# A change to a kernel

A Trainium2 kernel in raw Bass. Each change is traced through the code before it is run; then its result is given, and at the end why.

## The inputs

From the reference program:

~~~python
D_MODEL = 1024
BATCH = 1
SEQ = 1024
DEPTH = 1
GRID_W = 64
CTX_LEN = 256
EPS = 1e-6
ROPE_THETA = 10000.0
Q_BLOCK = 128
BRANCH_WIDTH = D_MODEL // 2
N_BRANCH = 3
DA_HEADS = 4
DA_V_DIM = BRANCH_WIDTH // DA_HEADS
DA_QK_DIM = DA_V_DIM // 2
POOL_WINDOWS = (2, 4, 8, 16)
POOL_GROUPS = 4
POOL_GROUP = BRANCH_WIDTH // POOL_GROUPS
WA_HEAD_DIM = 64
WA_HEADS = BRANCH_WIDTH // WA_HEAD_DIM
WA_KV_HEADS = 2
WA_GROUP = WA_HEADS // WA_KV_HEADS
WA_WINDOW = 128
WA_BLOCK = 128
D_FF = ((8 * D_MODEL + 3 * 256 - 1) // (3 * 256)) * 256
IN_SPLITS = (
    DA_HEADS * 2 * DA_QK_DIM,
    DA_HEADS * 2 * DA_QK_DIM,
    DA_HEADS * DA_V_DIM,
    BRANCH_WIDTH,
    WA_HEADS * WA_HEAD_DIM,
    WA_KV_HEADS * WA_HEAD_DIM,
    WA_KV_HEADS * WA_HEAD_DIM,
    N_BRANCH * D_MODEL,
)
kernel_name = 'hybrid_diffattn_pool_swa_adaln_block'
_drawn_inputs = setup_inputs
def setup_inputs(seed: int = 0) -> dict:
    key = jax.random.key(seed)
    ks = jax.random.split(key, 17)
    def nrm(k, shape, s):
        return jax.random.normal(k, shape, jnp.float32) * s
    return {
        'x': nrm(ks[0], (BATCH, SEQ, D_MODEL), 1.0),
        'c': nrm(ks[1], (BATCH, D_MODEL), 1.0),
        'ctx': nrm(ks[2], (BATCH, CTX_LEN, D_MODEL), 1.0),
        'c_ctx': nrm(ks[3], (D_MODEL,), 1.0),
        'w_ada': nrm(ks[4], (DEPTH, D_MODEL, 6 * D_MODEL), 0.5 * D_MODEL ** -0.5),
        'b_ada': nrm(ks[5], (DEPTH, 6 * D_MODEL), 0.02),
        'norm_g': 1.0 + nrm(ks[6], (DEPTH, 4, D_MODEL), 0.02),
        'w_in': nrm(ks[7], (DEPTH, D_MODEL, IN_WIDTH), D_MODEL ** -0.5),
        'da_lambda': nrm(ks[8], (DEPTH, 4, DA_QK_DIM), 0.1),
        'da_subln_g': 1.0 + nrm(ks[9], (DEPTH, DA_V_DIM), 0.02),
        'pool_w': nrm(ks[10], (DEPTH, POOL_GROUPS, POOL_GROUP, POOL_GROUP), POOL_GROUP ** -0.5),
        'pool_scale': 1.0 + nrm(ks[11], (DEPTH, BRANCH_WIDTH), 0.02),
        'wa_sink': nrm(ks[12], (DEPTH, WA_HEADS), 0.5),
        'w_branch': nrm(ks[13], (DEPTH, N_BRANCH, BRANCH_WIDTH, D_MODEL), BRANCH_WIDTH ** -0.5),
        'w_out': nrm(ks[14], (DEPTH, D_MODEL, D_MODEL), D_MODEL ** -0.5),
        'w_ffn_in': nrm(ks[15], (DEPTH, D_MODEL, 2 * D_FF), D_MODEL ** -0.5),
        'w_ffn_out': nrm(ks[16], (DEPTH, D_FF, D_MODEL), D_FF ** -0.5),
    }
def setup_inputs(seed=0):
    import zlib
    import numpy as np
    out = dict(_drawn_inputs(seed))
    spreads = {}
    factors = {'norm_g': 4.145, 'da_lambda': 5.024, 'da_subln_g': 8.0, 'pool_scale': 8.0, 'wa_sink': 8.0}
    for name, (base, spread) in spreads.items():
        noise = np.random.default_rng([zlib.crc32(name.encode()), seed]).standard_normal(out[name].shape)
        drawn = base * np.exp(spread * noise) if base else spread * noise
        out[name] = jnp.asarray(drawn.astype(out[name].dtype))
    for name, factor in factors.items():
        out[name] = (out[name] * factor).astype(out[name].dtype)
    return out
~~~

## The kernel

This version passes the check below. Parts that the changes do not touch are left out, as marked.

~~~python
import math
from contextlib import ExitStack
import numpy as np
import concourse.bass as bass
from concourse import mybir
F32 = mybir.dt.float32
F32R = mybir.dt.float32r
BF16 = mybir.dt.bfloat16
ALU = mybir.AluOpType
ACT = mybir.ActivationFunctionType
AX = mybir.AxisListType
P = 128
D = 1024
SEQ = 1024
CTX = 256
TOK = SEQ + CTX
KC = D // P
TL = SEQ // P
TT = TOK // P
HALF = 512
NH = SEQ // HALF
GRID_W = 64
# ... lines 23 to 40 left out
def parts_product(pe, out, stat, mov, first, last):
    (sh, sl), (mh, ml) = stat, mov
    pe.matmul(out, sh, mh, start=first, stop=False)
    pe.matmul(out, sh, ml, start=False, stop=False)
    return pe.matmul(out, sl, mh, start=False, stop=last)
class Chain:
    def __init__(self, eng, sem, base=0):
        self.eng, self.sem, self.base, self.n = eng, sem, base, 0
    def did(self, ins):
        ins.then_inc(self.sem, 1)
        self.n += 1
    def settle(self):
        self.eng.wait_ge(self.sem, self.base + self.n)
    def link(self, ins):
        self.did(ins)
        self.settle()
def prepare(nc, sem, banks, io, keep):
    h_hi, h_lo, ident, neg_lam, sub_g = keep["h_hi"], keep["h_lo"], keep["ident"], keep["neg_lam"], keep["sub_g"]
    AW = 256
    ADA, BUFS = 2 * D // AW, 4
    UN = [(c, k) for c in range(3) for k in range(KC)]
    with ExitStack() as ctx:
        sb = lambda n, s, d=F32: ctx.enter_context(nc.sbuf_tensor(n, s, d))
        xt = sb("xt", [P, TT, D])
        ada = [sb(f"ada{j}", [P, KC, AW]) for j in range(BUFS)]
        junk = sb("junk", [P, D])
        full = sb("full", [P, 4, HALF])
        row = sb("ada_row", [2, 2 * D])
        ROW_BANKS = 2 * D // HALF
        rows = keep["psum"][0:2, 4 * HALF:8 * HALF]
        cond = sb("cond", [P, 2, KC])
        econd = sb("econd", [P, 2, KC])
        silu = sb("silu", [P, KC, 2])
        ada_b = sb("ada_b", [P, 48])
        norm_g = sb("norm_g", [P, 4, KC])
        mod = sb("mod", [P, 2 * KC, 2])
        A = sb("A", [P, KC, 2])
        lamv = sb("lamv", [P, 4, HD])
        lamp = sb("lamp", [P, 2, HD])
        lamd = sb("lamd", [P, 4])
        ss = sb("ss", [P, TT])
        rs = sb("rs", [P, TT])
# ... lines 83 to 89 stand in the diff
        lam_dots, lam_exp = sem("pr_lam_dots"), sem("pr_lam_exp")
        CH = [range(0, 4), range(4, 8), range(8, 10)]
        block = ctx.enter_context(nc.Block())
        @block.sync
        def _(sp):
            for dst, src in ((cond, io["cT"]), (ada_b, io["b_adaT"]), (norm_g, io["norm_gT"]), (ident, io["ident"]),
                             (sub_g, io["sub_g"])):
                sp.dma_start(dst[:], src).then_inc(small_in, 16)
            sp.dma_start(lamv[:].rearrange("p a b -> p (a b)"),
                         io["da_lambda"].to_broadcast([P, 4 * HD])).then_inc(small_in, 16)
# ... lines 100 to 110 stand in the diff
            for j in range(2):
                sp.dma_start(keep["w_raw"][j][:], io["w_tok"][j]).then_inc(keep["w_in"][j], 16)
        @block.tensor
        def _(pe):
            pe.wait_ge(silu_ready, 1)
            for j in range(ADA):
                pe.wait_ge(ada_in[j % BUFS], 16 * (j // BUFS + 1))
                for k in range(KC):
# ... lines 119 to 152 stand in the diff
                    act.wait_ge(lo_ready[u % 2], u // 2 - 1)
                i = 1 if c == 2 else 0
                act.activation(full[:, u % 4, 0:w], banks[u % 4][:, 0:w], ACT.Identity, scale=A[:, k, i:i + 1],
                               bias=mod[:, k, i:i + 1]).then_inc(full_ready, 1)
        def low_part(eng, u, c, k):
            w, t0 = len(CH[c]) * P, CH[c][0] * P
            eng.wait_ge(hi_ready, u + 1)
            eng.tensor_tensor(h_lo[:, k, t0:t0 + w], full[:, u % 4, 0:w], h_hi[:, k, t0:t0 + w].bitcast(F32),
                              ALU.subtract).then_inc(lo_ready[u % 2], 1)
        @block.gpsimd
        def _(pool):
            for u, (c, k) in enumerate(UN):
                if u % 2:
                    low_part(pool, u, c, k)
        @block.vector
        def _(v):
            ch = Chain(v, dve)
            v.wait_ge(small_in, 96)
            v.wait_ge(e_ready, 1)
            ch.link(v.tensor_scalar(econd[:], econd[:], 1.0, None, ALU.add))
            ch.link(v.reciprocal(econd[:], econd[:]))
            v.tensor_tensor(silu[:].rearrange("p k c -> p c k"), cond[:], econd[:], ALU.mult).then_inc(silu_ready, 1)
            ch.link(v.tensor_tensor(keep["silu_x"][:], cond[:, 0, :], econd[:, 0, :], ALU.mult))
            for i in range(2):
                ins = v.tensor_tensor_reduce(out=lamp[:, i, :], in0=lamv[:, 2 * i, :], in1=lamv[:, 2 * i + 1, :],
                                             scale=1.0, scalar=0.0, op0=ALU.mult, op1=ALU.add,
                                             accum_out=lamd[:, i:i + 1])
            ins.then_inc(lam_dots, 1)
            v.wait_ge(lam_exp, 1)
# ... lines 182 to 199 stand in the diff
            ch.settle()
            for i in range(2):
# ... lines 202 to 207 stand in the diff
                if u % 2 == 0:
                    low_part(v, u, c, k)
def project(nc, sem, banks, io, keep):
    h_hi, h_lo, ident = keep["h_hi"], keep["h_lo"], keep["ident"]
    with ExitStack() as ctx:
        sb = lambda n, s, d=F32: ctx.enter_context(nc.sbuf_tensor(n, s, d))
        w_raw, w_in = keep["w_raw"], keep["w_in"]
        w_hi = [sb(f"w_hi{j}", [P, KC, GW], F32R) for j in range(2)]
        w_lo = [sb(f"w_lo{j}", [P, KC, GW], F32R) for j in range(2)]
        cosT, sinT = sb("cosT", [P, TL, HD]), sb("sinT", [P, TL, HD])
        raw = [sb(f"raw{j}", [P, GW]) for j in range(2)]
        rot = sb("rot", [P, UNITS, HD])
        swp = sb("swp", [P, UNITS, HD])
        cut = [sb(f"cut{j}", [P, UNITS, 2, HD], F32R) for j in range(2)]
        st = keep["st"]
        table_in = sem("pj_table_in")
# ... lines 224 to 232 left out
        def tiles(kind):
            return TL if kind == "q" else TT
        LOOP_KINDS, LAST_KINDS = ("kv", "kv"), ("kv", "q")
        LAST = 2
        def item(it, j, t):
            return (it * 2 + j) * TT + t
        def uses(it, j, t):
            return (it * 2 + j) * (TT // 2) + t // 2
# ... lines 241 to 269 left out
        def _(pe):
# ... lines 271 to 280 left out
            def turn_units(it, j, t, kind):
# ... lines 282 to 284 left out
                for u in range(units):
                    mm = pe.transpose(banks[4 + 2 * (t % 2) + u // 4][:, (u % 4) * P:(u % 4 + 1) * P],
                                      cut[t % 2][:, u, :, :].rearrange("p a d -> p (a d)").bitcast(F32), ident[:])
# ... lines 288 to 301 left out
        def _(act):
            def weight_hi(group, slot, k, landed):
                act.wait_ge(w_in[slot], landed)
                act.activation(w_hi[slot][:, k, :], w_raw[slot][:, k, :], ACT.Copy).then_inc(w_hi_ready, 1)
            def copy_units(it, j, t, kind):
# ... lines 307 to 311 left out
                ins = act.activation(st[t % 2][:, 0:n, :], banks[b][:, 0:n * P].rearrange("p (u n) -> p u n", n=P), ACT.Copy)
                if units > 4:
                    ins = act.activation(st[t % 2][:, 4:units, :],
                                         banks[b + 1][:, 0:(units - 4) * P].rearrange("p (u n) -> p u n", n=P), ACT.Copy)
                ins.then_inc(st_ready, 1)
            def turn(it, kinds, more):
                todo = [(j, t, kind) for j, kind in enumerate(kinds) for t in range(tiles(kind))]
                for i, (j, t, kind) in enumerate(todo):
# ... lines 320 to 323 left out
                    act.activation(raw[t % 2][:, col:GW], banks[(2 * j + t) % 4][:, col:GW], ACT.Copy).then_inc(raw_ready, 1)
                    if (j == 0 or more) and t < KC:
                        weight_hi(it * 2 + j + 1, 1 - j, t, 16 * (it + j + 1))
                    if j == 1 and not more and t < 2:
                        act.wait_ge(keep["f_in"][t], 16)
                        act.activation(keep["f_hi"][t][:], keep["f_raw"][t][:], ACT.Copy).then_inc(f_hi_ready, 1)
# ... lines 330 to 343 left out
        def weight_lo(eng, group, slot):
            for k in range(KC):
                eng.wait_ge(w_hi_ready, group * KC + k + 1)
                eng.tensor_tensor(w_lo[slot][:, k, :], w_raw[slot][:, k, :], w_hi[slot][:, k, :].bitcast(F32),
# ... lines 348 to 359 left out
        def _(v):
            def cut_tile(ch, it, j, t, kind):
                col, units, has_v = content(kind, t)
                src, c = raw[t % 2], cut[t % 2]
                v.wait_ge(raw_ready, item(it, j, t) + 1 + 4)
                v.wait_ge(turned, item(it, j, t) + 1)
                x = src[:, col:col + units * HD].rearrange("p (u d) -> p u d", d=HD)
# ... lines 367 to 379 left out
            OWN = 2 * (5 * TL + (TT - TL))
# ... lines 381 to 392 left out
def wide_product(pe, outs, stat, movs, first, last):
    sh, sl = stat
    for out, (mh, ml) in zip(outs, movs):
        pe.matmul(out, sh, mh, start=first, stop=False)
        pe.matmul(out, sh, ml, start=False, stop=False)
    for out, (mh, ml) in zip(outs, movs):
        mm = pe.matmul(out, sl, mh, start=False, stop=last)
    return mm
def features(nc, sem, banks, io, keep):
# ... lines 402 to 406 left out
    PAD = max(POOL_WINDOWS) // 2
# ... lines 408 to 410 left out
    with ExitStack() as ctx:
# ... lines 412 to 414 left out
        gst = [sb(f"gst{j}", [P, HALF]) for j in range(2)]
# ... lines 416 to 440 left out
        def _(sp):
            for dst, src in ((pw, io["pool_w"]), (pscale, io["pool_scaleT"]), (badaT, io["b_adaT"]), (ngT, io["norm_gT"])):
                sp.dma_start(dst[:], src).then_inc(small_in, 16)
# ... lines 444 to 450 left out
            def store_gate(f):
                for n in range(NH):
                    sp.wait_ge(gst_ready, (f - G) * NH + n + 1)
                    sp.dma_start(gates[f - G][:, n * HALF:(n + 1) * HALF], gst[n][:]).then_inc(gst_out[n], 16)
# ... lines 455 to 496 left out
        def _(pe):
            def tile(f, slot):
                pe.wait_ge(w_lo_ready, f + 1)
                pe.wait_ge(taken, f + 1)
                for k in range(KC):
                    mm = wide_product(pe, [banks[2 * slot + n][:, :] for n in range(NH)],
                                      (w_hi[slot][:, k, :], w_lo[slot][:, k, :]),
                                      [(h_hi[:, k, n * HALF:(n + 1) * HALF], h_lo[:, k, n * HALF:(n + 1) * HALF])
                                       for n in range(NH)], k == 0, k == KC - 1)
                mm.then_inc(acc_done, 1)
            def pool_tile(g):
# ... lines 508 to 512 left out
                wide_product(pe, [banks[4 + n][:, :] for n in range(NH)], (pw_hi[:, g, :], pw_lo[:, g, :]),
                             [(pl_hi[:, n * HALF:(n + 1) * HALF], pl_lo[:, n * HALF:(n + 1) * HALF])
# ... lines 515 to 526 left out
            def row_sums(i, first):
                for n in range(NH):
                    mm = pe.matmul(banks[first + n], ones[:], acc[:, 3 * i * D + n * HALF:3 * i * D + (n + 1) * HALF],
# ... lines 530 to 540 left out
        def _(act):
            def weight_hi(f, slot, landed):
                act.wait_ge(w_in[slot], landed)
                act.wait_ge(acc_done, f + 1)
                act.activation(w_hi[slot][:], w_raw[slot][:], ACT.Copy).then_inc(w_hi_ready, 1)
            def gate(f, slot):
                act.wait_ge(acc_done, f + 3)
                for n in range(NH):
                    act.wait_ge(gst_out[n], 16 * (f - G) + 16)
                    ins = act.activation(gst[n][:], banks[2 * slot + n][:, :], ACT.Sigmoid)
                    ins.then_inc(gst_ready, 1)
# ... lines 552 to 557 left out
            act.activation(pw_hi[:], pw[:], ACT.Copy).then_inc(pw_ready, 1)
            act.wait_ge(upad_clear, 1)
            for g in range(G):
# ... lines 561 to 563 left out
                act.activation(upad[:, PAD:PAD + SEQ], psum[:, 2 * HALF * (g % 2):2 * HALF * (g % 2 + 1)],
                               ACT.Copy).then_inc(u_ready, 1)
# ... lines 566 to 577 left out
        def weight_lo(eng, f, slot):
            eng.wait_ge(w_hi_ready, f + 1)
            eng.tensor_tensor(w_lo[slot][:], w_raw[slot][:], w_hi[slot][:].bitcast(F32), ALU.subtract).then_inc(w_lo_ready, 1)
# ... lines 581 to 586 left out
        def _(v):
# ... lines 588 to 597 left out
            def branch(g):
# ... lines 599 to 601 left out
                v.tensor_scalar(yb[:], psum[:, 4 * HALF:6 * HALF], pscale[:, g:g + 1], None, ALU.mult).then_inc(yb_ready, 1)
            for g, w in enumerate(POOL_WINDOWS):
                v.wait_ge(u_ready, g + 1)
                src, width, step, i = upad, SEQ + 2 * PAD, 1, 0
                while step < w:
                    dst = win[i]
                    ch.link(v.tensor_tensor(dst[:, 0:width - step], src[:, 0:width - step], src[:, step:width], ALU.add))
                    src, width, step, i = dst, width - step, 2 * step, 1 - i
                other = win[i]
                v.wait_ge(inv_in, 16 * (g + 1))
                ch.link(v.tensor_tensor(other[:, 0:SEQ], src[:, PAD - w // 2:PAD - w // 2 + SEQ], inv, ALU.mult))
# ... lines 613 to 621 left out
            with v.Fori(0, A_TURNS) as it:
                own = Chain(v, dve, it * (4 * (KC - 1)) + n0)
                for q in range(4):
# ... lines 625 to 627 left out
                    for k in range(1, KC):
                        ins = v.scalar_tensor_tensor(out=out, in0=piece[q % 2][:, k, :], scalar=silu_x[:, k:k + 1], in1=out,
                                                     op0=ALU.mult, op1=ALU.add)
                        if k < KC - 1:
                            own.link(ins)
                    ins.then_inc(piece_used, 1)
# ... lines 634 to 643 left out
            for i in range(2):
# ... lines 645 to 647 left out
                fin.link(v.tensor_tensor(out, psum[:, (6 - 2 * i) * HALF:(8 - 2 * i) * HALF], brow, ALU.add))
                v.tensor_tensor(out, out, grow, ALU.mult).then_inc(row_used, 1)
def load_head(io, sp, h, buffers, landed):
    q, k, ks, val = buffers
    src = io["stacks_da"][h]
    for dst, s in ((q[:], src[0:2, :, 0:SEQ]), (k[:], src[2:4])):
        sp.dma_start(dst.bitcast(F32), s.rearrange("s p n -> p s n")).then_inc(landed, 16)
    for a, b in ((0, HD), (HD, 0)):
        sp.dma_start(ks[a:a + HD].bitcast(F32), src[2:4, b:b + HD].rearrange("s p n -> p s n")).then_inc(landed, 16)
# ... lines 657 to 660 left out
def load_window_qk(io, sp, kv, buffers, landed):
    qs, k_st, k_sw = buffers
    k = io["stacks_wa"][2 + kv]
    for dst, a, b in ((k_st, 0, 0), (k_st, HD, HD), (k_sw, 0, HD), (k_sw, HD, 0)):
        for d0, s0, w in ((0, SEQ, CTX), (CTX, 0, SEQ)):
            sp.dma_start(dst[a:a + HD, d0:d0 + w].bitcast(F32), k[b:b + HD, s0:s0 + w]).then_inc(landed, 16)
    for n in range(WA_GROUP):
        h = kv * WA_GROUP + n
        src = io["stacks_wa"][h - 6 if h >= 6 else h + 4]
        sp.dma_start(qs[n // 2][:, n % 2, 0:SEQ].bitcast(F32), src[:, 0:SEQ]).then_inc(landed, 16)
def diff(nc, sem, banks, io, keep):
    psum, ident, neg_lam, o, ss = keep["psum"], keep["ident"], keep["neg_lam"], keep["o"], keep["o_ss"]
    TILES = 2 * TL
    LAG_TURN, LAG_AV = 2, 3
    COLS = [(0, HALF), (HALF, HALF), (2 * HALF, TOK - 2 * HALF)]
    with ExitStack() as ctx:
        sb = lambda n, s, d=F32: ctx.enter_context(nc.sbuf_tensor(n, s, d))
        heads = [keep["head0"], (sb("q_st1", [P, 2, SEQ], F32R), sb("k_st1", [P, 2, TOK], F32R), sb("k_sw1", [P, 2, TOK], F32R),
                                 sb("val1", [P, TT, P]))]
# ... lines 680 to 682 left out
        at = [sb(f"at{b}", [P, TT, P]) for b in range(2)]
        junk = sb("junk_d", [P, P])
# ... lines 685 to 691 left out
        a_ready, av_done, o_ready, sq_done, dve = sem("da_a"), sem("da_av"), sem("da_o"), sem("da_sq"), sem("da_dve")
        turned, free = ([sem(f"da_{n}{b}") for b in range(2)] for n in ("turned", "free"))
        RING = ("last", "low", "high")
        KEYS = {"low": range(0, 4), "high": range(4, 8), "last": range(8, TT)}
# ... lines 696 to 710 left out
        def _(pe):
# ... lines 712 to 727 left out
            def turn(it, t, i, what):
                b, bank = use(it, i, what)
                for n, k in enumerate(KEYS[what]):
                    mm = pe.transpose(bank[:, n * P:(n + 1) * P], a[t % 2][:, k * P:(k + 1) * P], ident[:])
                return b, mm
            def products(t, bank):
                for k in range(TT):
                    mm = pe.matmul(bank[:, 2 * P:3 * P], at[t % 2][:, k, :], val[t // TL][:, k, :], start=(k == 0), stop=(k == TT - 1))
# ... lines 736 to 763 left out
        def _(act):
            def exp(it, i, s):
# ... lines 766 to 769 left out
                act.activation(e[i % 2][s][:], psum[:, 3 * s * HALF:3 * s * HALF + TOK], ACT.Exp, scale=SCALE,
                               bias=neg_m[:, i % 2, s:s + 1], accum_out=sums[:, i % 2, s:s + 1]).then_inc(exp_done[s], 1)
            def copy_out(it, i, what):
# ... lines 773 to 775 left out
                act.activation(at[t % 2][:, tiles[0]:tiles[-1] + 1, :],
                               banks[6 + b].rearrange("p (k n) -> p k n", n=P), ACT.Copy).then_inc(free[b], 1)
            def copy_last(it, i):
# ... lines 779 to 781 left out
                if t >= 1:
                    act.activation(o[:, bass.ds(it * TILES + (t - 1), 1), :].rearrange("p a n -> p (a n)"),
                                   banks[6 + b][:, 2 * P:3 * P], ACT.Copy, scale=rec[:, (t - 1) % 4, 0:1]).then_inc(o_ready, 1)
                if t < TILES:
                    act.activation(at[t % 2][:, 8:TT, :], banks[6 + b][:, 0:2 * P].rearrange("p (k n) -> p k n", n=P), ACT.Copy)\
# ... lines 787 to 790 left out
            def square(it, t):
                col = it * TILES + t
                act.wait_ge(o_ready, it * TILES + t + 1)
                act.wait_ge(sq_done, it * TILES + t + 1)
                act.activation(junk[:], o[:, bass.ds(col, 1), :].rearrange("p a n -> p (a n)"), ACT.Square,
                               accum_out=ss[:, bass.ds(col, 1)]).then_inc(sq_done, 1)
            act.sem_inc(sq_done, 1)
# ... lines 798 to 814 left out
        def _(v):
            def maximum(ch, it, i, s):
                v.wait_ge(sc_done[s], it * TILES + i + 1)
                ch.link(v.tensor_reduce(mx[:, s:s + 1], psum[:, 3 * s * HALF:3 * s * HALF + TOK], AX.X, ALU.max))
# ... lines 819 to 846 left out
def window(nc, sem, banks, io, keep):
    psum, ident, y_hi, y_lo = keep["psum"], keep["ident"], keep["y_hi"], keep["y_lo"]
    o_da, ss, sub_g = keep["o"], keep["o_ss"], keep["sub_g"]
# ... lines 850 to 854 left out
    with ExitStack() as ctx:
        sb = lambda n, s, d=F32: ctx.enter_context(nc.sbuf_tensor(n, s, d))
        q_st, k_st, k_sw = window_buffers(keep)
        val = sb("wval", [P, TT, HD])
# ... lines 859 to 870 left out
        ss_ready, root_ready, rms_ready, on_ready, ya_hi_ready = (
            sem(f"wa_{n}") for n in ("ss", "root", "rms", "on", "ya_hi"))
# ... lines 873 to 878 left out
        def squares(u):
            todo = [(s, k) for s in range(2) for k in range(len(tiles_of(u)))]
            return [todo[n:n + 4] for n in range(0, len(todo), 4)]
        STEPS = UN + 3
        ring = {}
        for i in range(STEPS):
            if 0 <= i - 2 < UN:
                ring["av", i - 2, 0] = len(ring)
            if 0 <= i - 1 < UN:
                for part in range(len(squares(i - 1))):
# ... lines 889 to 898 left out
        def ya_part(part, kv, g):
            return part[0][:, bass.ds(kv * 2 + g // NH, 1), g % NH * HALF:(g % NH + 1) * HALF].rearrange("p a q -> p (a q)")
        block = ctx.enter_context(nc.Block())
        @block.sync
        def _(sp):
            def load_v(kv):
                v = io["vals"][DA_HEADS].rearrange("t p (g d) -> g p t d", g=WA_KV)[kv]
                sp.dma_start(val[:, 2:TT, :], v[:, 0:TL, :]).then_inc(v_in, 16)
                sp.dma_start(val[:, 0:2, :], v[:, TL:TT, :]).then_inc(v_in, 16)
# ... lines 908 to 924 left out
        def _(pe):
# ... lines 926 to 929 left out
            def scores(kv, u):
# ... lines 931 to 935 left out
                for s in range(2):
                    pe.wait_ge(exp_done[s], kv * UN + u + 1)
                    q = q_st[pair][:, s, blk * P:(blk + 1) * P]
                    pe.matmul(banks[2 * s][:, CTX:HALF], q, k_st[:, 0:CTX], start=True, stop=False)
                    pe.matmul(banks[2 * s][:, CTX:HALF], q, k_sw[:, 0:CTX], start=False, stop=True)
# ... lines 941 to 946 left out
            def turn(kv, u):
                for s in range(2):
                    pe.wait_ge(exp_done[s], kv * UN + u + 2)
                for part, todo in enumerate(squares(u)):
                    b, bank = use(kv, "turn", u, part)
                    for n, (s, k) in enumerate(todo):
                        mm = pe.transpose(bank[:, n * P:(n + 1) * P], e[u % 2][s][:, k * P:(k + 1) * P], ident[:])
                    mm.then_inc(turned[b], 1)
            def products(kv, u):
                if u == 0:
                    pe.wait_ge(v_in, V_DMAS * kv + V_DMAS)
                for part in range(len(squares(u))):
# ... lines 959 to 967 left out
            def out(kv, u):
                pe.wait_ge(o_ready, kv * UN + u + 1)
                b, bank = use(kv, "out", u)
                pe.transpose(bank[:, 0:P], o[u % 2][:].rearrange("p s d -> p (s d)"), ident[:]).then_inc(turned[b], 1)
            def turn_da(kv, g):
                pe.wait_ge(on_ready, kv * GROUPS + g + 1)
                b, bank = use(kv, "da", g)
                for n in range(4):
                    mm = pe.transpose(bank[:, n * P:(n + 1) * P], on[g % 2][:, n, :], ident[:])
# ... lines 977 to 991 left out
        def _(act):
            def exp(kv, u, s):
# ... lines 994 to 997 left out
                if u >= 2:
                    b, used = slot(kv, "turn", u - 2, len(squares(u - 2)) - 1)
                    act.wait_ge(turned[b], used + 1)
                act.activation(e[u % 2][s][:, 0:keys], psum[:, 2 * s * HALF + CTX:2 * s * HALF + CTX + keys], ACT.Exp, scale=SCALE,
                               bias=neg_m[:, u % 2, s:s + 1], accum_out=sums[:, u % 2, s:s + 1]).then_inc(exp_done[s], 1)
# ... lines 1003 to 1005 left out
            def copy_out(kv, u):
                b, used = slot(kv, "turn", u, 0)
                act.wait_ge(turned[b], used + 1)
                act.activation(pt[u % 2][:, 0, 0:4, :], banks[4 + b].rearrange("p (k n) -> p k n", n=P), ACT.Copy)\
                   .then_inc(free[b], 1)
            def output_hi(kv, u):
                b, used = slot(kv, "out", u)
                act.wait_ge(turned[b], used + 1)
                dst = y_hi[2][:, bass.ds(kv * 2 + u % 2, 1), u // 2 * P:(u // 2 + 1) * P].rearrange("p a q -> p (a q)")
                act.activation(dst, banks[4 + b][:, 0:P], ACT.Copy).then_inc(yc_hi_ready, 1)
            act.wait_ge(ss_ready, 1)
            act.activation(ss[:], ss[:], ACT.Sqrt).then_inc(root_ready, 1)
            act.wait_ge(const_in, 32)
            act.activation(mask_r[:], mask, ACT.Copy).then_inc(const_ready, 1)
            act.activation(ident_r[:], ident[:], ACT.Copy).then_inc(const_ready, 1)
            for s in range(2):
                act.sem_inc(exp_done[s], 1)
            def da_hi(kv, g):
                b, used = slot(kv, "da", g)
                act.wait_ge(turned[b], used + 1)
                act.activation(ya_part(y_hi, kv, g), banks[4 + b], ACT.Copy, scale=sub_g[:, 0:1]).then_inc(ya_hi_ready, 1)
# ... lines 1027 to 1040 left out
        def _(pool):
# ... lines 1042 to 1049 left out
            with pool.Fori(0, WA_KV) as kv:
                for g in range(GROUPS):
                    pool.wait_ge(ya_hi_ready, kv * GROUPS + g + 1)
                    col = kv * (4 * GROUPS) + 4 * g
                    nc.gpsimd.tensor_tensor(on[g % 2][:], o_da[:, bass.ds(col, 4), :],
                                            ss[:, bass.ds(col, 4)].unsqueeze(2).to_broadcast([P, 4, P]), ALU.mult)\
                      .then_inc(on_ready, 1)
        @block.vector
        def _(v):
            def maximum(ch, kv, u, s):
                keys = len(tiles_of(u)) * P
                v.wait_ge(sc_done[s], kv * UN + u + 1)
                ch.link(v.tensor_reduce(mx[:, s:s + 1], psum[:, 2 * s * HALF + CTX:2 * s * HALF + CTX + keys], AX.X, ALU.max))
# ... lines 1063 to 1083 left out
            def copy_out(kv, u, part):
                b, used = slot(kv, "turn", u, part)
                v.wait_ge(turned[b], used + 1)
                for n0, s, k0, cnt in split_runs(squares(u)[part]):
                    ins = v.tensor_copy(pt[u % 2][:, s, k0:k0 + cnt, :],
                                        banks[4 + b][:, n0 * P:(n0 + cnt) * P].rearrange("p (k n) -> p k n", n=P))
                ins.then_inc(free[b], 1)
# ... lines 1091 to 1102 left out
            v.tensor_scalar(ss[:], ss[:], 1.0 / DA_V, EPS, ALU.mult, ALU.add).then_inc(ss_ready, 1)
            v.wait_ge(root_ready, 1)
            v.reciprocal(ss[:], ss[:]).then_inc(rms_ready, 1)
# ... lines 1106 to 1111 left out
            with v.Fori(0, WA_KV) as kv:
                ch = Chain(v, dve, kv * OWN + 1)
                for i in range(STEPS):
# ... lines 1115 to 1120 left out
                    if 0 <= i - 1 < UN:
                        for part in range(1, len(squares(i - 1))):
# ... lines 1123 to 1138 left out
def merge(nc, sem, banks, io, keep):
# ... lines 1140 to 1142 left out
    with ExitStack() as ctx:
# ... lines 1144 to 1168 left out
        def _(pe):
            def tile(t, j, phase):
                pe.wait_ge(w_lo_ready, t + 1)
                for i in range(3):
                    r = (3 * phase + i) % 4
                    pe.wait_ge(taken, t * 3 + i + 1)
                    for k in range(BC):
                        mm = wide_product(pe, [banks[2 * r + n] for n in range(NH)],
                                          (w_hi[j][:, i, k, :], w_lo[j][:, i, k, :]),
                                          [(y_hi[i][:, k, n * HALF:(n + 1) * HALF], y_lo[i][:, k, n * HALF:(n + 1) * HALF])
# ... lines 1179 to 1184 left out
        def _(act):
            with act.Fori(0, TURNS) as it:
                for j in range(2):
                    act.wait_ge(w_in[j], it * 16 + 16)
                    act.wait_ge(acc_done, (it * 2 + j) * 3 + 1)
                    act.activation(w_hi[j][:], w_raw[j][:], ACT.Copy).then_inc(w_hi_ready, 1)
        def weight_lo(eng, t, j):
            eng.wait_ge(w_hi_ready, t + 1)
            eng.tensor_tensor(w_lo[j][:], w_raw[j][:], w_hi[j][:].bitcast(F32), ALU.subtract).then_inc(w_lo_ready, 1)
# ... lines 1194 to 1200 left out
        def _(v):
# ... lines 1202 to 1206 left out
            with v.Fori(0, TURNS // 2) as it:
                ch = Chain(v, dve, it * OWN)
                for q in range(4):
# ... lines 1210 to 1212 left out
                    for i in range(3):
                        r = (3 * q + i) % 4
                        v.wait_ge(acc_done, t * 3 + i + 8)
                        ins = v.tensor_tensor(out if i == 0 else tmp[:], psum[:, 2 * r * HALF:2 * (r + 1) * HALF],
                                              g[q % 2][:, i, :], ALU.mult)
                        ins.then_inc(taken, 1)
# ... lines 1219 to 1225 left out
def residual(nc, sem, banks, io, keep):
    psum, ident, m, h_hi, h_lo = keep["psum"], keep["ident"], keep["m"], keep["h2_hi"], keep["h2_lo"]
    A2, B2, row = keep["A2"], keep["B2"], keep["gate_row"]
    RAW = 4
    with ExitStack() as ctx:
# ... lines 1231 to 1235 left out
        junk, xn = sb("o_junk", [P, D], BF16), sb("o_xn", [P, D])
        full = sb("o_full", [P, KC, P])
        w_raw = [w[:] for w in keep["stage"]] + [xn[:], full[:].rearrange("p k q -> p (k q)")]
        ss, rs = sb("o_ss", [P, 2, 2]), sb("o_rs", [P, 2, 2])
        x_in, x_out = ([sem(f"rs_{n}{j}") for j in range(2)] for n in ("x_in", "x_out"))
        w_hi_ready, w_lo_ready, m_hi_ready, m_lo_ready = (sem(f"rs_{n}") for n in ("w_hi", "w_lo", "m_hi", "m_lo"))
        acc_done, ss_ready, mean_ready, root_ready, taken = (sem(f"rs_{n}") for n in ("acc", "ss", "mean", "root", "taken"))
# ... lines 1243 to 1245 left out
        def _(sp):
# ... lines 1247 to 1253 left out
            for t in range(TL):
# ... lines 1255 to 1257 left out
                sp.dma_start(x[t % 2][:], io["x"][t * P:(t + 1) * P, :]).then_inc(x_in[t % 2], 16)
# ... lines 1259 to 1268 left out
        def _(pe):
            def turn(t):
# ... lines 1271 to 1273 left out
                for k in range(KC):
                    mm = pe.transpose(turned_x(t, k), xn[:, k * P:(k + 1) * P], ident[:])
                mm.then_inc(turned, 1)
            for t in range(TL):
# ... lines 1278 to 1280 left out
                for k in range(KC):
                    if t == 0:
                        pe.wait_ge(w_lo_ready, k + 1)
                    for n in range(NH):
                        mm = parts_product(pe, banks[2 * (t % 2) + n], (m_hi[t % 2][:, k, :], m_lo[t % 2][:, k, :]),
                                           (w_hi[:, k, n * HALF:(n + 1) * HALF], w_lo[:, k, n * HALF:(n + 1) * HALF]),
# ... lines 1287 to 1292 left out
        def _(act):
            def cut_m(t):
                if t >= 2:
                    act.wait_ge(acc_done, t - 1)
                act.activation(m_hi[t % 2][:], m[:, :, t * P:(t + 1) * P], ACT.Copy).then_inc(m_hi_ready, 1)
            def cut_ff(j):
                act.wait_ge(acc_done, TL - 1 + j)
                act.wait_ge(keep["i_in"][j], 16)
                act.activation(m_hi[j][:], w_raw[j].rearrange("p (k c) -> p k c", c=P), ACT.Copy).then_inc(m_hi_ready, 1)
# ... lines 1302 to 1308 left out
            for k in range(KC):
                act.wait_ge(w_in[k % RAW], 16 * (k // RAW + 1))
                act.activation(w_hi[:, k, :], w_raw[k % RAW], ACT.Copy).then_inc(w_hi_ready, 1)
            cut_m(1)
            for t in range(TL):
                acc = psum[:, 2 * (t % 2) * HALF:2 * (t % 2 + 1) * HALF]
# ... lines 1315 to 1317 left out
                act.activation(junk[:], acc, ACT.Square, accum_out=ss[:, t % 2, 0:1]).then_inc(ss_ready, 1)
                act.wait_ge(mean_ready, 2 * t + 1)
                act.activation(rs[:, t % 2, 0:1], ss[:, t % 2, 0:1], ACT.Sqrt).then_inc(root_ready, 1)
# ... lines 1321 to 1328 left out
                act.activation(junk[:], x[t % 2][:], ACT.Square, accum_out=ss[:, t % 2, 1:2]).then_inc(ss_ready, 1)
                act.wait_ge(mean_ready, 2 * t + 2)
                act.activation(rs[:, t % 2, 1:2], ss[:, t % 2, 1:2], ACT.Sqrt).then_inc(root_ready, 1)
# ... lines 1332 to 1347 left out
        def _(v):
# ... lines 1349 to 1360 left out
            for t in range(TL):
                acc = psum[:, 2 * (t % 2) * HALF:2 * (t % 2 + 1) * HALF]
                root = lambda i: rs[:, t % 2, i:i + 1]
                v.wait_ge(ss_ready, 2 * t + 1)
                v.tensor_scalar(ss[:, t % 2, 0:1], ss[:, t % 2, 0:1], 1.0 / D, EPS, ALU.mult, ALU.add).then_inc(mean_ready, 1)
# ... lines 1366 to 1369 left out
                ch.link(v.scalar_tensor_tensor(out=xn[:], in0=acc, scalar=root(0), in1=row[:], op0=ALU.mult, op1=ALU.mult))
                v.sem_inc(taken, 1)
                v.wait_ge(x_in[t % 2], 16 * (t // 2 + 1))
                v.tensor_tensor(x[t % 2][:], x[t % 2][:], xn[:], ALU.add).then_inc(x_ready, 1)
                v.wait_ge(ss_ready, 2 * t + 2)
                v.tensor_scalar(ss[:, t % 2, 1:2], ss[:, t % 2, 1:2], 1.0 / D, EPS, ALU.mult, ALU.add).then_inc(mean_ready, 1)
# ... lines 1376 to 1387 left out
def ffn_in(nc, sem, banks, io, keep):
# ... lines 1389 to 1391 left out
    with ExitStack() as ctx:
# ... lines 1393 to 1395 left out
        act_g = [sb(f"i_act{j}", [P, HALF]) for j in range(2)]
# ... lines 1397 to 1410 left out
        def _(pe):
            with pe.Fori(0, TURNS) as it:
                for b in range(DEPTH):
# ... lines 1414 to 1416 left out
                    for k in range(KC):
                        mm = wide_product(pe, [banks[2 * b + n] for n in range(NH)],
                                          (w_hi[b % 2][:, k, :], w_lo[b % 2][:, k, :]),
                                          [(h_hi[:, k, n * HALF:(n + 1) * HALF], h_lo[:, k, n * HALF:(n + 1) * HALF])
# ... lines 1421 to 1423 left out
        def _(act):
            def weight_hi(b, slot, landed):
                act.wait_ge(w_in[slot], landed)
                act.wait_ge(acc_done, b + 1)
                act.activation(w_hi[slot][:], w_raw[slot], ACT.Copy).then_inc(w_hi_ready, 1)
# ... lines 1429 to 1442 left out
        def weight_lo(eng, b, slot):
            eng.wait_ge(w_hi_ready, b + 1)
            eng.tensor_tensor(w_lo[slot][:], w_raw[slot], w_hi[slot][:].bitcast(F32), ALU.subtract).then_inc(w_lo_ready, 1)
# ... lines 1446 to 1463 left out
def ffn_out(nc, sem, banks, io, keep):
    psum, f, w_raw, w_in = keep["psum"], keep["f"], keep["stage"], keep["u_in"]
    T = 4
# ... lines 1467 to 1469 left out
    with ExitStack() as ctx:
# ... lines 1471 to 1475 left out
        row = sb("late_row", [P, D])
        junk = sb("u_junk", [P, D], BF16)
        ss = sb("u_ss", [P, 2 * T])
        x_in, row_in = [sem(f"fo_x_in{t}") for t in range(T)], sem("fo_row_in")
        w_hi_ready, w_lo_ready, f_hi_ready, f_lo_ready, acc_k, acc_done = (
            sem(f"fo_{n}") for n in ("w_hi", "w_lo", "f_hi", "f_lo", "acc_k", "acc"))
        ss_ready, mean_ready, root_ready, y_ready, out_ready, stored, dve = (
            sem(f"fo_{n}") for n in ("ss", "mean", "root", "y", "out", "stored", "dve"))
# ... lines 1484 to 1499 left out
        def _(sp):
            sp.dma_start(row[:], io["late_row"].to_broadcast([P, D])).then_inc(row_in, 16)
            def load_x(c, t):
                if c:
                    sp.wait_ge(out_ready, (c - 1) * T + t + 1)
                sp.dma_start(x[t][:], io["x_mid"][c * T + t]).then_inc(x_in[t], 16)
# ... lines 1506 to 1562 left out
        def _(act):
            def cut(c, k, q):
# ... lines 1565 to 1568 left out
                act.activation(w_hi[j][:], w_raw[S % 2][:], ACT.Copy).then_inc(w_hi_ready, 1)
                act.activation(f_hi[j][:], f[:, k, c * HALF:(c + 1) * HALF], ACT.Copy).then_inc(f_hi_ready, 1)
            def norms(c):
                for t in range(T):
# ... lines 1573 to 1576 left out
                    act.activation(junk[:], psum[:, 2 * t * HALF:2 * (t + 1) * HALF], ACT.Square,
                                   accum_out=ss[:, n:n + 1]).then_inc(ss_ready, 1)
                    act.wait_ge(mean_ready, n + 1)
                    act.activation(ss[:, n:n + 1], ss[:, n:n + 1], ACT.Sqrt).then_inc(root_ready, 1)
# ... lines 1581 to 1583 left out
        def _(pool):
# ... lines 1585 to 1589 left out
            def add(c):
                for t in range(T):
                    n = c * T + t
                    pool.wait_ge(y_ready, n + 1)
                    pool.wait_ge(x_in[t], 16 * (c + 1))
# ... lines 1595 to 1597 left out
        def _(v):
# ... lines 1599 to 1604 left out
            def scale(c):
                v.wait_ge(row_in, 16)
                for t in range(T):
# ... lines 1608 to 1610 left out
                    v.tensor_scalar(one, one, 1.0 / D, EPS, ALU.mult, ALU.add).then_inc(mean_ready, 1)
# ... lines 1612 to 1618 left out
def tables():
    f = np.float32
    rows = SEQ // GRID_W
    row = np.repeat(np.arange(rows, dtype=f), GRID_W)
# ... lines 1623 to 1664 left out
def program(nc, io, upto=99):
    with ExitStack() as ctx:
        lasting = lambda name: ctx.enter_context(nc.semaphore(name))
        taken = []
        def sem(name):
            taken.append(nc.alloc_semaphore(name=name))
            return taken[-1]
        tensor = lambda stack, n, s, d=F32, side="left": stack.enter_context(nc.sbuf_tensor(n, s, d, side=side))
        psum = ctx.enter_context(nc.psum_tensor("psum", [P, 8 * HALF], F32))
        banks = [psum[:, i * HALF:(i + 1) * HALF] for i in range(8)]
# ... lines 1675 to 1749 left out
~~~

## The check

Each version is built for the chip and then run in the instruction-level simulator with its race detector on. The run must end, and the outputs must be finite and agree with the reference within bounds. A version can fail by a data race, a semaphore race, a deadlock, NaN or inf, wrong values, a read of memory that it has not written, or a refusal by the build. The simulator fills memory that was never written with NaN and refuses most reads of bytes that still belong to an earlier tile. The race detector takes semaphore waits and drains, with what follows from them, as order. Queue order serves between TensorE's matmuls and transposes, except in the row-tile case below; on another engine it does not order a compute instruction's write after an earlier compute instruction's read, whatever the distance. It also counts as data races, when nothing orders them, two engines on one PSUM bank and 32-partition quadrant, reads included; two matmuls from different row tiles of one tiling mode into one bank and quadrant; and two Pool instructions in which different Q7 cores both read or both write the same 16 partitions, the cores being counted from each operand's start partition. A wait on an engine's compute instruction covers its earlier compute instructions. Most reads of SBUF or PSUM bytes last written under another tensor's name are refused, padding included.

## Change 1, to the kernel above

~~~diff
--- before.py
+++ after.py
@@ -83,7 +83,7 @@
         small_in, x_in = sem("pr_small_in"), [sem(f"pr_x_in{j}") for j in range(3)]
         ada_in = [sem(f"pr_ada_in{j}") for j in range(BUFS)]
         e_ready, silu_ready, ada_used, ab_ready = sem("pr_e"), sem("pr_silu"), sem("pr_ada_used"), sem("pr_ab")
-        row_ready, ada_turned = sem("pr_row"), sem("pr_ada_turned")
+        row_ready, ada_turned = [sem(f"pr_row{j}") for j in range(2)], sem("pr_ada_turned")
         sq_done, mean_ready, rs_ready, xn_ready = sem("pr_sq"), sem("pr_mean"), sem("pr_rs"), sem("pr_xn")
         turned, full_ready, hi_ready, dve = sem("pr_turned"), sem("pr_full"), sem("pr_hi"), sem("pr_dve")
         lo_ready = [sem(f"pr_lo{j}") for j in range(2)]
@@ -100,11 +100,12 @@
             xv = io["x"].rearrange("(t p) d -> p t d", p=P)
             cv = io["ctx"].rearrange("(t p) d -> p t d", p=P)
             av = io["w_ada"].rearrange("(k p) n -> p k n", p=P)
-            sp.dma_start(xt[:, 0:4, :], xv[:, 0:4, :]).then_inc(x_in[0], 16)
             for j in range(ADA):
                 if j >= BUFS:
                     sp.wait_ge(ada_used, j - BUFS + 1)
                 sp.dma_start(ada[j % BUFS][:], av[:, :, j * AW:(j + 1) * AW]).then_inc(ada_in[j % BUFS], 16)
+                if j == 2:
+                    sp.dma_start(xt[:, 0:4, :], xv[:, 0:4, :]).then_inc(x_in[0], 16)
                 if j == ADA - 3:
                     sp.dma_start(xt[:, 4:8, :], xv[:, 4:8, :]).then_inc(x_in[1], 16)
             sp.dma_start(xt[:, 8:10, :], cv).then_inc(x_in[2], 16)
@@ -119,34 +120,48 @@
                     mm = pe.matmul(rows[:, j * AW:(j + 1) * AW], silu[:, k, :], ada[j % BUFS][:, k, :], start=(k == 0),
                                    stop=(k == KC - 1))
                 mm.then_inc(ada_used, 1)
-            pe.wait_ge(row_ready, ROW_BANKS)
-            for n in range(2 * KC):
-                mm = pe.transpose(banks[4][:, 2 * n:2 * n + 2], row[:, n * P:(n + 1) * P], ident[0:2, 0:2])
-            mm.then_inc(ada_turned, 1)
+            def turn_ada():
+                for j in range(2):
+                    pe.wait_ge(row_ready[j], ROW_BANKS // 2)
+                for n in range(2 * KC):
+                    mm = pe.transpose(banks[4][:, 2 * n:2 * n + 2], row[:, n * P:(n + 1) * P], ident[0:2, 0:2])
+                mm.then_inc(ada_turned, 1)
             for u, (c, k) in enumerate(UN):
+                if u == 4:
+                    turn_ada()
                 pe.wait_ge(xn_ready, [4, 8, 10][c])
                 if u >= 4:
                     pe.wait_ge(full_ready, u - 3)
                 for j, t in enumerate(CH[c]):
                     mm = pe.transpose(banks[u % 4][:, j * P:(j + 1) * P], xt[:, t, k * P:(k + 1) * P], ident[:])
                 mm.then_inc(turned, 1)
+        def copy_rows(eng, first):
+            for j in range(first, ROW_BANKS, 2):
+                eng.wait_ge(ada_used, (j + 1) * HALF // AW)
+                dst, src = row[:, j * HALF:(j + 1) * HALF], banks[4 + j][0:2, :]
+                ins = eng.activation(dst, src, ACT.Copy) if first else eng.tensor_copy(dst, src)
+                ins.then_inc(row_ready[first], 1)
         @block.scalar
         def _(act):
             act.wait_ge(small_in, 96)
             act.activation(econd[:], cond[:], ACT.Exp, scale=-1.0).then_inc(e_ready, 1)
             act.wait_ge(lam_dots, 1)
             act.activation(lamd[:, 2:4], lamd[:, 0:2], ACT.Exp).then_inc(lam_exp, 1)
-            for t in range(TT):
-                if t in (0, 4, 8):
-                    act.wait_ge(x_in[t // 4], 16)
-                if t:
-                    act.wait_ge(sq_done, t)
-                act.activation(junk[:], xt[:, t, :], ACT.Square, accum_out=ss[:, t:t + 1]).then_inc(sq_done, 1)
-                if t == CH[t // 4][-1]:
-                    act.wait_ge(mean_ready, t // 4 + 1)
-                    act.activation(rs[:, t // 4 * 4:t + 1], ss[:, t // 4 * 4:t + 1], ACT.Sqrt).then_inc(rs_ready, 1)
+            def squares(c):
+                act.wait_ge(x_in[c], 16)
+                for t in CH[c]:
+                    if t:
+                        act.wait_ge(sq_done, t)
+                    act.activation(junk[:], xt[:, t, :], ACT.Square, accum_out=ss[:, t:t + 1]).then_inc(sq_done, 1)
+                act.wait_ge(mean_ready, c + 1)
+                act.activation(rs[:, CH[c][0]:t + 1], ss[:, CH[c][0]:t + 1], ACT.Sqrt).then_inc(rs_ready, 1)
+            squares(0)
+            squares(1)
+            copy_rows(act, 1)
             act.wait_ge(ab_ready, 2)
             for u, (c, k) in enumerate(UN):
+                if u == KC:
+                    squares(2)
                 w = len(CH[c]) * P
                 act.wait_ge(turned, u + 1)
                 if u >= 4:
@@ -182,18 +197,17 @@
             ch.did(v.scalar_tensor_tensor(out=neg_lam[:], in0=lamd[:, 3:4], scalar=-LAM_INIT, in1=lamd[:, 2:3],
                                           op0=ALU.add, op1=ALU.subtract))
             ch.link(v.tensor_scalar(sub_g[:], sub_g[:], 1.0 - LAM_INIT, None, ALU.mult))
-            for c in range(3):
+            def normalize(c):
                 a, b = CH[c][0], CH[c][-1] + 1
                 v.wait_ge(sq_done, b)
                 v.tensor_scalar(ss[:, a:b], ss[:, a:b], 1.0 / D, EPS, ALU.mult, ALU.add).then_inc(mean_ready, 1)
                 v.wait_ge(rs_ready, c + 1)
                 ch.link(v.reciprocal(rs[:, a:b], rs[:, a:b]))
-                if c == 2:
-                    for j in range(ROW_BANKS):
-                        v.wait_ge(ada_used, (j + 1) * HALF // AW)
-                        v.tensor_copy(row[:, j * HALF:(j + 1) * HALF], banks[4 + j][0:2, :]).then_inc(row_ready, 1)
                 for t in CH[c]:
                     v.tensor_scalar(xt[:, t, :], xt[:, t, :], rs[:, t:t + 1], None, ALU.mult).then_inc(xn_ready, 1)
+            normalize(0)
+            normalize(1)
+            copy_rows(v, 0)
             v.wait_ge(ada_turned, 1)
             for i in range(2):
                 ch.did(v.tensor_tensor(mod[:, :, i], banks[4][:, i:4 * KC:2], ada_b[:, 0:2 * KC], ALU.add))
@@ -202,6 +216,8 @@
                 v.scalar_tensor_tensor(out=A[:, :, i], in0=mod[:, KC:2 * KC, i], scalar=1.0, in1=norm_g[:, 0, :],
                                        op0=ALU.add, op1=ALU.mult).then_inc(ab_ready, 1)
             for u, (c, k) in enumerate(UN):
+                if u == KC:
+                    normalize(2)
                 w, t0 = len(CH[c]) * P, CH[c][0] * P
                 v.wait_ge(full_ready, u + 1)
                 v.tensor_copy(h_hi[:, k, t0:t0 + w], full[:, u % 4, 0:w]).then_inc(hi_ready, 1)
~~~

### Trace

1. The hunks, in order.
 - Semaphores: `row_ready` becomes two, `pr_row0` and `pr_row1`.
 - Sync queue: the load of `xt[:, 0:4, :]` moves from before the `ada` loads to after load j=2. `x_in[0]` is otherwise unchanged.
 - Tensor queue: the 16 transposes of `row` into bank 4 become `turn_ada()`, called at u == 4. It waits on both `row_ready` semaphores for `ROW_BANKS // 2`.
 - New `copy_rows(eng, first)`: copies banks 4 and 6 (first=0) or 5 and 7 (first=1) into `row`.
 - Scalar queue: `squares(0)`, `squares(1)`, `copy_rows(act, 1)`, then the unit loop with `squares(2)` at u == 8.
 - Vector queue: `normalize(0)`, `normalize(1)`, `copy_rows(v, 0)`, with `normalize(2)` at u == 8 of the unit loop.

2. Constants. AW=256 and D=1024 give ADA=8 and BUFS=4. ROW_BANKS = 2048/512 = 4, and HALF//AW = 2. UN lists c outermost: u 0..7 is c=0, 8..15 is c=1, 16..23 is c=2.

3. Sync queue. Loads j=0,1,2 go out, then x part 0, then j=3. j=4 waits `ada_used` 1, and j=5 waits 2, followed by x part 1. j=6 and 7 wait 3 and 4, and then x part 2 goes. Could the ada loop stall on x? The matmuls wait only on `silu_ready` and `ada_in`. `silu_ready` comes from Vector after `small_in` 96 and `e_ready` 1, neither of which involves x. The lambda handshake (`lam_dots`, `lam_exp`) does not involve x either. The x loads therefore always arrive.
 Slot j%4 is refilled only after the matmuls of j-4 are counted, so no two loads of one `ada_in` semaphore are in flight together.

4. Row copies against matmuls. Matmul group j writes columns j*256 of `rows`, in bank 4+j//2. Vector copy j=0 waits `ada_used` 2 and reads bank 4 (groups 0,1). Scalar copy j=1 waits 4 and reads bank 5 (groups 2,3). Vector copy j=2 waits 6 and reads bank 6. Scalar copy j=3 waits 8 and reads bank 7. Each bank is complete when read, and later groups write only later banks. Can the two copying engines meet in one bank? Vector holds 4 and 6 and Scalar 5 and 7, so they cannot. The tensor engine's next writes are units 0..3 in banks 0..3.
 The second group of a bank has `start=True`, which clears flags over the whole bank, but the first group has finished by then, and the Trainium skill's PSUM page says that only bits are cleared, not data.

5. Operands. `eng.activation(dst, src, ACT.Copy)` takes `[2, 512]` fp32 from PSUM to SBUF, and `tensor_copy` takes the same shape. Both engines may read PSUM, and the start partition is 0. `first` is 1 for Scalar and 0 for Vector, so each method goes to its own engine. The four copies cover columns 0..2047 of `row`, all of what the transposes read, and only partitions 0 and 1 are read.

6. `turn_ada`. `pe.wait_ge(row_ready[j], 2)` for j=0 and 1. Semaphore 0 gets two increments from Vector, semaphore 1 two from Scalar. Could different increments meet the wait? Each semaphore has one producer and the wait needs its full total; the split into two semaphores settles it.
 The transposes write bank 4, columns 0..31, on 128 partitions. The earlier reader of bank 4 is Vector's j=0 copy, counted in `row_ready[0]`. Vector reads bank 4 again after `ada_turned` 1. Units 4 onward write `banks[u % 4]`, never bank 4, so `mod` is read without a conflict.

7. Deadlock around u=4. The tensor engine does units 0..3 with `xn_ready` 4 only, which `normalize(0)` supplies. It then needs the row copies. Vector reaches its copies after `normalize(1)`, which needs `sq_done` 8 and `rs_ready` 2. Scalar supplies these in `squares(0)` and `squares(1)`, which need x parts 0 and 1 plus `mean_ready` 1 and 2. None of these waits on a transpose. Scalar then copies banks 5 and 7 and waits `ab_ready` 2. Vector waits `ada_turned` 1. Both row counts reach 2, the transposes run, Vector computes `mod` and `A`, and `ab_ready` reaches 2.
 Unit 4 waits `full_ready` 1, which Scalar gives after `turned` 1. `turn_ada` stands ahead of that wait, so the circle is open.

8. Deadlock around u=8. Scalar finishes units 0..7, then runs `squares(2)`. Unit 7 needs `turned` 8 and `lo_ready[1]` 2, that is units 1 and 3 of Pool. Pool needs `hi_ready` 4, which Vector gives before it reaches u == 8. `squares(2)` waits `x_in[2]`, then `sq_done` 8 and 9, and `mean_ready` 3. Vector finishes unit 7 on `full_ready` 8, which Scalar issued before `squares(2)`. It then enters `normalize(2)`, waits `sq_done` 10, raises `mean_ready` to 3, and waits `rs_ready` 3, which the Sqrt supplies. Both are at the same point with nothing from u=8 needed.
 Units 8..15 of the tensor engine need `xn_ready` 8, already given. Unit 16 needs 10, given at Vector's u == 8. Its `full_ready` 13 comes from Scalar's unit 12, after `squares(2)`. The last unit, 23, waits `full_ready` 20, which is also reachable.

9. Data order of the moved third chunk. Scalar's squares read `xt` tiles 8 and 9. Vector overwrites them only after `sq_done` 10, which covers both reads. `junk` is rewritten after `sq_done` t, including t=8. `ss[:, 8:10]` goes accumulate, Vector scale after `sq_done` 10, Sqrt after `mean_ready` 3. `rs[:, 8:10]` is inverted in place after `rs_ready` 3, and `ch.link` waits for that before the scalar operand is read. `t` after the loop is 3, 7 or 9, so the Sqrt slices are 0:4, 4:8 and 8:10, as before.
 The tensor engine reads tiles 8 and 9 only at u ≥ 16, behind `xn_ready` 10.

10. Vector's `Chain` counter. `normalize` uses the same `ch`, so `n` rises in program order. `ch.settle()` after the `mod` adds waits for the total so far. The link in `normalize(2)` adds one more increment and waits for the new total. No other engine is shown waiting on `dve`.

11. The `full` ring at u=8. Scalar waits `lo_ready[0]` 3, covering units 0, 2 and 4, so slot 0 of unit 4 is released. Its high copy precedes its low part through `hi_ready`. The waits are those of the old loop. Scalar reads banks 0..3 here while the tensor engine refills bank u%4 only after `full_ready` u-3.

12. Names and scope. `normalize(c)` and `squares(c)` bind their own `c`, so the loop's `c` survives the call and `w` is then computed from it. `turn_ada` keeps its own `j` and `mm`, and it signals `ada_turned` itself. `ident` is visible to the tensor engine through `silu_ready`, which follows `small_in` 96.
 No tensor is added, only one semaphore; the total count cannot be formed from the printed lines, and growth is one.

13. Weighing. No race, cycle or changed value followed from any step. The riskiest new access is the transpose into bank 4 while two engines evacuate banks 4 to 7 in turn; the waits on `row_ready[0]` and `row_ready[1]` for 2 each close it. The riskiest new rendezvous, at u == 8, is met from both sides before either needs unit 8. The forecast is that the version passes.

Verdict before the run: it passes the check (chance of passing: 94 in 100).

### Result

The version passed the check. It also gave the right result on a Trainium2 chip.

## Why change 1 passed

A near version deadlocked:

~~~text
DeadlockException: Deadlock detected!
simulate(): machine quiescent with 38 timeline(s) still parked — deadlock:
  core 0 I-190: parked on SemWait { wait: SyncWait { sync_type: semaphore, id: 122, ant_name: Some("pr_full"), wait_mode: sem_ge_imm, wait_value: Some(1), wait_reg: None }, receive_overhead_ns: 29 }
  core 0 I-329: parked on SemWait { wait: SyncWait { sync_type: semaphore, id: 118, ant_name: Some("pr_mean"), wait_mode: sem_ge_imm, wait_value: Some(3), wait_reg: None }, receive_overhead_ns: 8 }
[cut]
~~~

From that version to this one:

~~~diff
--- before.py
+++ after.py
@@ -148,17 +148,19 @@
             act.wait_ge(lam_dots, 1)
             act.activation(lamd[:, 2:4], lamd[:, 0:2], ACT.Exp).then_inc(lam_exp, 1)
-            for t in range(TT):
-                if t == CH[2][0]:
-                    copy_rows(act, 1)
-                if t in (0, 4, 8):
-                    act.wait_ge(x_in[t // 4], 16)
-                if t:
-                    act.wait_ge(sq_done, t)
-                act.activation(junk[:], xt[:, t, :], ACT.Square, accum_out=ss[:, t:t + 1]).then_inc(sq_done, 1)
-                if t == CH[t // 4][-1]:
-                    act.wait_ge(mean_ready, t // 4 + 1)
-                    act.activation(rs[:, t // 4 * 4:t + 1], ss[:, t // 4 * 4:t + 1], ACT.Sqrt).then_inc(rs_ready, 1)
+            def squares(c):
+                act.wait_ge(x_in[c], 16)
+                for t in CH[c]:
+                    if t:
+                        act.wait_ge(sq_done, t)
+                    act.activation(junk[:], xt[:, t, :], ACT.Square, accum_out=ss[:, t:t + 1]).then_inc(sq_done, 1)
+                act.wait_ge(mean_ready, c + 1)
+                act.activation(rs[:, CH[c][0]:t + 1], ss[:, CH[c][0]:t + 1], ACT.Sqrt).then_inc(rs_ready, 1)
+            squares(0)
+            squares(1)
+            copy_rows(act, 1)
             act.wait_ge(ab_ready, 2)
             for u, (c, k) in enumerate(UN):
+                if u == KC:
+                    squares(2)
                 w = len(CH[c]) * P
                 act.wait_ge(turned, u + 1)
~~~

The easiest place to break is the third chunk's handshake. Vector raises `mean_ready` to 3 only inside `normalize(2)`, which now stands at `if u == KC:` in its unit loop, after it has waited for `full_ready` 1 to 8. Those eight increments come from Scalar's unit loop. Scalar must therefore issue units 0 to 7 before it waits for `mean_ready` 3. Its own `if u == KC:` with `squares(2)` secures that: both engines reach the exchange with nothing from unit 8 outstanding.

The near version kept all ten squares in `for t in range(TT):` ahead of the unit loop. At t = 9 Scalar waited for `mean_ready` 3 while `full_ready` was still 0. The message shows both sides: I-329 is parked on `pr_mean` for 3, which is Scalar's wait, and I-190 on `pr_full` for 1. The message names no engine for I-190. It is likely Vector at u = 0 or the tensor engine at u = 4, since both wait for that value. The deciding rule comes from the code: an engine's later instruction cannot supply a count that its earlier wait indirectly needs.

The trace in hindsight. The forecast was right. Step 8 decided it: it runs both engines through units 0 to 7 and shows that the last of them needs only `full_ready` 8, `turned` 8 and `lo_ready[1]` 2, before either enters the third-chunk exchange. Step 7 closes the earlier possible circle, where `turn_ada()` at u = 4 needs row copies from both engines. Step 12 left the semaphore total unformed because those lines are not all printed; the accepted build settles that doubt. The clean run on a chip gave the right result as well.

To carry over. When one step of a two-engine handshake is moved into a later loop, check that the partner's matching wait also stands after every increment that the moved step's engine needs to get there. Run both queues by hand to the meeting point, here `u == KC`.
